# A change to a kernel

A Trainium2 kernel in Tile. Each change is traced through the code before it is run; then its result is given, and at the end why.

## The inputs

From the reference program:

~~~python
D_MODEL = 1024
BATCH = 1
SEQ = 2048
DEPTH = 1
N_MEM = 256
CONV_WIDTH = D_MODEL // 2
CONV_KERNEL = 31
RET_WIDTH = D_MODEL - CONV_WIDTH
RET_HEADS = 4
RET_HEAD_DIM = RET_WIDTH // RET_HEADS
RET_CHUNK = 128
ROPE_BASE = 10000.0
IN_COLS = 2 * CONV_WIDTH + 4 * RET_WIDTH
SPLITS = (CONV_WIDTH, 2 * CONV_WIDTH, 2 * CONV_WIDTH + RET_WIDTH,
          2 * CONV_WIDTH + 2 * RET_WIDTH, 2 * CONV_WIDTH + 3 * RET_WIDTH)
XATTN_HEADS = 4
XATTN_HEAD_DIM = D_MODEL // XATTN_HEADS
D_FF = 4 * D_MODEL
LN_EPS = 1e-5
DN_ALPHA = (2.0 * DEPTH) ** 0.25
DN_BETA = (8.0 * DEPTH) ** -0.25
kernel_name = "deepnorm_conformer_retention_hybrid"
_first_inputs = setup_inputs
_narrow_inputs = setup_inputs
~~~

The reference program's inputs, by name, type and shape:

~~~text
x: float32 [1, 2048, 1024]
mem: float32 [1, 256, 1024]
w_in: float32 [1, 1024, 3072]
conv_w: float32 [1, 31, 512]
conv_b: float32 [1, 512]
conv_ln_g: float32 [1, 512]
conv_ln_b: float32 [1, 512]
ret_gn_g: float32 [1, 512]
ret_gn_b: float32 [1, 512]
w_out: float32 [1, 1024, 1024]
ln1_g: float32 [1, 1024]
ln1_b: float32 [1, 1024]
w_xq: float32 [1, 1024, 1024]
w_xk: float32 [1, 1024, 1024]
w_xv: float32 [1, 1024, 1024]
w_xo: float32 [1, 1024, 1024]
ln2_g: float32 [1, 1024]
ln2_b: float32 [1, 1024]
w_up: float32 [1, 1024, 4096]
w_down: float32 [1, 4096, 1024]
ln3_g: float32 [1, 1024]
ln3_b: float32 [1, 1024]
~~~

## The kernel

This version passes the check below. Parts that the changes do not touch are left out, as marked.

~~~python
import math
from contextlib import ExitStack
import numpy as np
import concourse.bass as bass
import concourse.tile as tile
from concourse import mybir
from concourse.masks import make_identity
from concourse._compat import with_exitstack
F32 = mybir.dt.float32
F32R = mybir.dt.float32r
AF = mybir.ActivationFunctionType
ALU = mybir.AluOpType
PSUM = bass.MemoryType.PSUM
P = 128
D = 1024
S = 2048
KT = D // P
T = 1024
NH = S // T
CW = 512
TAPS = 31
HEADS = 4
HD = 128
NMEM = 256
XH = 4
DFF = 4096
FT = DFF // P
EPS = 1e-5
ALPHA = 2.0 ** 0.25
BUFS = {"X": 16, "Ya": 10, "Yb": 6, "Z": 8, "R": 4, "B": 2, "Ha": 2, "Hb": 3, "Hc": 3}
@with_exitstack
def hybrid_layer(ctx: ExitStack, tc: tile.TileContext, a: dict, out: bass.AP):
    nc = tc.nc
    pe, dve, act, pool, sp = nc.tensor, nc.vector, nc.scalar, nc.gpsimd, nc.sync
    scratch = ctx.enter_context(tc.tile_pool(name="scratch", bufs=1, space=bass.MemoryType.DRAM))
    cu_d = scratch.tile([4, P, S], F32, name="cu_d")
    rt_d = scratch.tile([4, P, S], F32, name="rt_d")
    x1_d = scratch.tile([S, D], F32, name="x1_d")
    x2_d = scratch.tile([S, D], F32, name="x2_d")
    const = ctx.enter_context(tc.tile_pool(name="const", bufs=1))
    small = ctx.enter_context(tc.tile_pool(name="small", bufs=4))
    slots = ctx.enter_context(tc.tile_pool(name="slots", bufs=1))
    psum = ctx.enter_context(tc.tile_pool(name="psum", bufs=1, space=PSUM))
    def sb(tag, shape, name, dtype=F32):
        return slots.tile(shape, dtype, name=name, tag=tag, bufs=BUFS[tag])
    def pp(name, cols=512):
        return psum.tile([P, cols], F32, name=name, tag="p", bufs=3)
    def pt_(name):
        return psum.tile([P, 512], F32, name=name, tag="t", bufs=1)
    def psm(name, cols=512):
        return psum.tile([P, cols], F32, name=name, tag="s", bufs=2)
    def pw(name):
        return psum.tile([P, 1024], F32, name=name, tag="w", bufs=1)
    last_load = [None]
    def follow(ins, other):
        tc.add_manual_dep(ins.ins, other.ins.name,
                          mybir.DependencyInfo(mybir.DependencyClass.NoSync, mybir.DependencyReason.DATA),
                          reason="load order")
    def load(dst, src):
        i = sp.dma_start(dst, src)
        if last_load[0] is not None:
            follow(i, last_load[0])
        last_load[0] = i
        return i
    ident = const.tile([P, P], F32, name="ident")
    make_identity(nc, ident)
    eps_t = const.tile([P, 1], F32, name="eps_t")
    pool.memset(eps_t, EPS)
    mhalf = const.tile([P, 4], F32, name="mhalf")
    pool.memset(mhalf, -0.5)
    def passes(ps, lhi, llo, rhi, rlo, first, last):
        pe.matmul(ps, lhsT=lhi, rhs=rhi, start=first, stop=False)
        pe.matmul(ps, lhsT=lhi, rhs=rlo, start=False, stop=False)
        return pe.matmul(ps, lhsT=llo, rhs=rhi, start=False, stop=last)
    def lo_pool(lo, raw, hi):
        pool.tensor_tensor(lo, raw, hi.bitcast(F32), op=ALU.subtract)
    def lo_dve(lo, raw, hi):
        dve.tensor_tensor(lo, raw, hi.bitcast(F32), op=ALU.subtract)
    def mean_rstd(src, width):
        n = width // 512
        st = small.tile([P, 2, 6], F32, name="st", tag="st")
        for i in range(n):
            dve.bn_stats(st[:, i, :], src[:, i * 512:(i + 1) * 512])
        mv = small.tile([P, 2], F32, name="mv", tag="mv")
        dve.bn_aggr(mv, st[:, :n, :])
        rs = small.tile([P, 1], F32, name="rs", tag="rs")
        pool.tensor_tensor(rs, mv[:, 1:2], eps_t, op=ALU.add)
        pool.tensor_tensor(rs, rs, mhalf[:, :1], op=ALU.pow)
        return mv, rs
    def layer_norm(z, g, b, dst, fast=False):
        mv, rs = mean_rstd(z, D)
        if fast:
            for n in range(2):
                sl = slice(n * 512, (n + 1) * 512)
                dve.scalar_tensor_tensor(z[:, sl], z[:, sl], mv[:, 0:1], g[:, sl], op0=ALU.subtract, op1=ALU.mult)
                dve.scalar_tensor_tensor(z[:, sl], z[:, sl], rs, b[:, sl], op0=ALU.mult, op1=ALU.add)
                sp.dma_start(dst[:, sl], z[:, sl])
            return None
        nb = small.tile([P, 1], F32, name="nb", tag="nb")
        dve.scalar_tensor_tensor(nb, mv[:, 0:1], -1.0, rs, op0=ALU.mult, op1=ALU.mult)
        act.activation(z, z, AF.Identity, scale=rs, bias=nb)
        pool.tensor_tensor(z, z, g, op=ALU.mult)
        dve.tensor_tensor(z, z, b, op=ALU.add)
        return sp.dma_start(dst, z)
    convw = const.tile([P, 4, TAPS], F32, name="convw")
    convb = const.tile([P, 4], F32, name="convb")
    halo = const.tile([P, 4, TAPS - 1], F32, name="halo")
    mask = const.tile([P, P], F32, name="mask")
    vsc = const.tile([P, HEADS], F32, name="vsc")
    epsn = const.tile([P, HEADS], F32, name="epsn")
    gng = const.tile([P, HEADS], F32, name="gng")
    gnb = const.tile([P, HEADS], F32, name="gnb")
    def load_consts():
        load(convw, a["conv_w"])
        load(convb, a["conv_b"])
        load(mask, a["mask"])
        load(vsc, a["vsc"])
        load(epsn, a["epsn"])
        load(gng, a["ret_gn_g"])
        load(gnb, a["ret_gn_b"])
        dve.tensor_scalar(convw, convw, 0.5, None, op0=ALU.mult)
        dve.tensor_scalar(gng, gng, 0.5, None, op0=ALU.mult)
        dve.tensor_scalar(gnb, gnb, 0.5, None, op0=ALU.mult)
    pending = []
    def pump(n):
        for _ in range(min(n, len(pending))):
            pending.pop(0)()
    def queue_conv(h, c, u):
        state = {}
        def first():
            state["acc"] = pw("cacc")
            dve.tensor_scalar(state["acc"], u[:, 0:T], convw[:, c, 0:1], convb[:, c:c + 1],
                              op0=ALU.mult, op1=ALU.add)
        def tap(k):
            dve.scalar_tensor_tensor(state["acc"], u[:, k:k + T], convw[:, c, k:k + 1],
                                     state["acc"], op0=ALU.mult, op1=ALU.add)
        def last():
            tap(TAPS - 1)
            ev = sb("Z", [P, T], "cev")
            act.copy(ev, state["acc"])
            sp.dma_start(cu_d[c, :, h * T:(h + 1) * T], ev)
        pending.append(first)
        for k in range(1, TAPS - 1):
            pending.append(lambda k=k: tap(k))
        pending.append(last)
    def load_x(h, tb, k):
        raw = sb("R", [P, 2, 512], "xraw")
        t0 = h * T + tb * 512
        load(raw, a["xT"][:, k:k + 2, t0:t0 + 512])
        hi = sb("X", [P, 2, 512], "xhi", F32R)
        lo = sb("X", [P, 2, 512], "xlo", F32R)
        act.copy(hi, raw)
        lo_dve(lo, raw, hi)
        return hi, lo
    def load_w(g, k):
        raw = sb("R", [P, 2, 384], "wraw")
        load(raw, a["w_in"][g][:, k:k + 2, :])
        hi = sb("Ya" if k < 6 else "Yb", [P, 2, 384], "whi", F32R)
        lo = sb("Ya" if k < 4 else "Yb", [P, 2, 384], "wlo", F32R)
        act.copy(hi, raw)
        lo_pool(lo, raw, hi)
        return hi, lo
    cd = [(1.0 - 2.0 ** (-5 - i)) ** P for i in range(HEADS)]
    states = sb("Z", [P, 2, HEADS, P], "states")
    later = []
    def tick(mms, flush=False):
        while later:
            cur = later[:]
            later.clear()
            for fn in cur:
                nxt = fn(mms)
                if nxt is not None:
                    later.append(nxt)
            mms = None
            if not flush:
                break
    def behind(ins, mms, at):
        if mms:
            follow(ins, mms[min(at, len(mms) - 1)])
    def head_tile(h, hd, tt, xs, wg, sg, gn):
        xt = xs[tt // 4]
        tk = slice((tt % 4) * P, (tt % 4 + 1) * P)
        gi = h * (T // P) + tt
        aux = sb("Hc", [P, 4, P], "aux")
        sp.dma_start(aux[:, 0:2, :], a["rope"][gi])
        ps = pp("pjh", 384)
        mms = []
        for k in range(KT):
            xh, xl = xt[k // 2]
            wh, wl = wg[k // 2]
            mms.append(passes(ps, xh[:, k % 2, tk], xl[:, k % 2, tk], wh[:, k % 2, :], wl[:, k % 2, :], k == 0, k == KT - 1))
        qk4 = ps[:, 0:256].rearrange("p (g s d) -> p g s d", g=2, s=2)
        rab = sb("Ha", [P, 512], "rab")
        def v4(t):
            return t.rearrange("p (g s d) -> p g s d", g=2, s=2)
        def tab(i):
            return aux[:, i, :].rearrange("p (s d) -> p s d", s=2).unsqueeze(1).broadcast_to([P, 2, 2, 64])
        dve.tensor_tensor(v4(rab[:, 0:256]), qk4, tab(0), op=ALU.mult)
        dve.tensor_tensor(v4(rab[:, 256:512]), qk4[:, :, ::-1, :], tab(1), op=ALU.mult)
        vt = aux[:, 2, :]
        act.activation(vt, ps[:, 256:384], AF.Copy, scale=vsc[:, hd:hd + 1])
        qkb = sb("Hb", [P, 512], "qkb")
        qk, qkT = qkb[:, 0:256], qkb[:, 256:512]
        pool.tensor_tensor(qk, rab[:, 0:256], rab[:, 256:512], op=ALU.add)
        new, old = states[:, gi % 2, hd, :], states[:, (gi + 1) % 2, hd, :]
        sT = aux[:, 3, :]
        j = tt % 4
        if j == 0:
            gn["yr"] = sb("B", [P, 2, 512], "yr")
            gn["bst"] = small.tile([P, 4, 6], F32, name="bst", tag="bst")
            gn["mv"] = small.tile([P, 4, 2], F32, name="mv4", tag="mv4")
        yr, bst, mv4 = gn["yr"], gn["bst"], gn["mv"]
        ysb = yr[:, 0, :]
        def s1(mms):
            pt = pt_("pt")
            behind(pe.transpose(pt[:, 0:P], qk[:, 0:P], ident), mms, 4)
            pe.transpose(pt[:, P:2 * P], qk[:, P:2 * P], ident)
            act.copy(qkT, pt[:, 0:256])
            psW = psm("psW", P)
            behind(pe.matmul(psW, lhsT=qk[:, P:2 * P], rhs=vt, start=True, stop=True), mms, 5)
            if gi == 0:
                act.copy(new, psW)
            else:
                dve.scalar_tensor_tensor(new, old, cd[hd], psW, op0=ALU.mult, op1=ALU.add)
            psS = psm("psS", P)
            behind(pe.matmul(psS, lhsT=qkT[:, P:2 * P], rhs=qkT[:, 0:P], start=True, stop=True), mms, 7)
            dve.scalar_tensor_tensor(sT, psS, 1.0 / cd[hd], mask, op0=ALU.mult, op1=ALU.mult)
            return s2
        def s2(mms):
            psY = psm("psY", P)
            behind(pe.matmul(psY, lhsT=sT, rhs=vt, start=True, stop=gi == 0), mms, 2)
            if gi:
                pe.matmul(psY, lhsT=qkT[:, 0:P], rhs=old, start=False, stop=True)
            act.copy(ysb[:, j * P:(j + 1) * P], psY)
            dve.bn_stats(bst[:, j, :], ysb[:, j * P:(j + 1) * P])
            dve.bn_aggr(mv4[:, j, :], bst[:, j, :])
            if j < 3:
                return None
            rs4 = small.tile([P, 4], F32, name="rs4", tag="rs4")
            pool.tensor_tensor(rs4, mv4[:, :, 1], epsn[:, hd:hd + 1].broadcast_to([P, 4]), op=ALU.add)
            pool.tensor_tensor(rs4, rs4, mhalf, op=ALU.pow)
            for i in range(4):
                y = ysb[:, i * P:(i + 1) * P]
                dve.tensor_scalar(y, y, mv4[:, i, 0:1], rs4[:, i:i + 1], op0=ALU.subtract, op1=ALU.mult)
            return s3
        def s3(mms):
            pyt = pt_("pyt")
            for i in range(4):
                t = pe.transpose(pyt[:, i * P:(i + 1) * P], ysb[:, i * P:(i + 1) * P], ident)
                if i == 0:
                    behind(t, mms, 1)
            r = yr[:, 1, :]
            act.activation(r, pyt, AF.Identity, scale=gng[:, hd:hd + 1], bias=gnb[:, hd:hd + 1])
            tb = tt // 4
            pool.tensor_tensor(r, r, sg[:, tb * 512:(tb + 1) * 512], op=ALU.mult)
            t0 = h * T + tb * 512
            sp.dma_start(rt_d[hd, :, t0:t0 + 512], r)
        tick(mms)
        later.append(s1)
    KP = range(0, KT, 2)
    groups = [(h, c, part) for h in range(NH) for c in range(4) for part in range(2)]
    wq = {}
    def load_group(i):
        if i < len(groups):
            h, c, part = groups[i]
            wq[i] = [load_w(c + 4 * part, k) for k in KP]
    xs = [[], []]
    wq[0] = []
    for k in KP:
        xs[0].append(load_x(0, 0, k))
        wq[0].append(load_w(0, k))
    load_consts()
    xs[1] = [load_x(0, 1, k) for k in KP]
    load_group(1)
    nxs = None
    for gi, (h, c, part) in enumerate(groups):
        wg = wq.pop(gi)
        if part == 0:
            u = sb("Z", [P, TAPS - 1 + T], "u")
            if h == 0:
                pool.memset(u[:, :TAPS - 1], 0.0)
            else:
                pool.tensor_copy(u[:, :TAPS - 1], halo[:, c, :])
            sg = sb("Z", [P, T], "sg")
            for tb in range(2):
                ps = [pp("pj") for _ in range(3)]
                th = sb("Z", [P, 2, 512], "th")
                o = TAPS - 1 + tb * 512
                mms = []
                def proj(j, k):
                    wh, wl = wg[k // 2]
                    xh, xl = xs[tb][k // 2]
                    w = slice(j * P, (j + 1) * P)
                    mms.append(passes(ps[j], wh[:, k % 2, w], wl[:, k % 2, w], xh[:, k % 2, :], xl[:, k % 2, :],
                                      k == 0, k == KT - 1))
                if gi == 0 and tb == 0:
                    for k in range(KT):
                        for j in (1, 0, 2):
                            proj(j, k)
                else:
                    for j in (1, 0, 2):
                        for k in range(KT):
                            proj(j, k)
                act.activation(th[:, 0, :], ps[1], AF.Tanh, scale=0.5)
                dve.scalar_tensor_tensor(u[:, o:o + 512], th[:, 0, :], 1.0, ps[0], op0=ALU.add, op1=ALU.mult)
                act.activation(th[:, 1, :], ps[2], AF.Tanh, scale=0.5)
                dve.scalar_tensor_tensor(sg[:, tb * 512:(tb + 1) * 512], th[:, 1, :], 1.0, ps[2],
                                         op0=ALU.add, op1=ALU.mult)
                tick(mms)
                if tb == 0:
                    load_group(gi + 2)
                pump(8)
            if h + 1 < NH:
                pool.tensor_copy(halo[:, c, :], u[:, T:T + TAPS - 1])
            pump(TAPS)
            queue_conv(h, c, u)
        else:
            gn = {}
            for tt in range(T // P):
                head_tile(h, c, tt, xs, wg, sg, gn)
                if tt == 3 and c == 3 and h + 1 < NH:
                    nxs = [[load_x(h + 1, tb, k) for k in KP] for tb in range(2)]
                if tt == 3:
                    load_group(gi + 2)
                pump(2)
            if nxs is not None:
                xs, nxs = nxs, None
    wout = {}
    def load_out(k):
        raw = sb("R", [P, D], "worw")
        load(raw, a["w_out"][k])
        hi = sb("X", [P, D], "wohi", F32R)
        lo = sb("X", [P, D], "wolo", F32R)
        act.copy(hi, raw)
        (lo_pool if k % 2 else lo_dve)(lo, raw, hi)
        wout[k] = (hi, lo)
    def bcast(tag, names, width):
        t = sb(tag, [P, len(names), width], "bc_" + names[0])
        for i, n in enumerate(names):
            load(t[:, i, :], a[n].partition_broadcast(P))
        return [t[:, i, :] for i in range(len(names))]
    order = [4, 5, 6, 7, 0, 1, 2, 3]
    for k in order:
        load_out(k)
    clg, clb = bcast("Ya", ["conv_ln_g", "conv_ln_b"], CW)
    blk = {}
    ready = {}
    def prep_b(tt, mms=None):
        if tt % 2 == 0:
            t0 = tt * P
            for nm, src in (("c", cu_d), ("r", rt_d)):
                blk[nm] = sb("Ya", [P, 4, 256], nm + "blk")
                load(blk[nm], src[:, :, t0:t0 + 256].rearrange("c p t -> p c t"))
        cblk, rblk = blk["c"], blk["r"]
        tk = slice((tt % 2) * P, (tt % 2 + 1) * P)
        xr = sb("Z", [P, D], "xr")
        load(xr, a["x"][tt * P:(tt + 1) * P, :])
        hhi = sb("Yb", [P, KT, P], "hhi", F32R)
        hlo = sb("Yb", [P, KT, P], "hlo", F32R)
        act.copy(hhi[:, 4:8, :], rblk[:, :, tk])
        lo_pool(hlo[:, 4:8, :], rblk[:, :, tk], hhi[:, 4:8, :])
        pt = pt_("bt")
        for c in range(4):
            t = pe.transpose(pt[:, c * P:(c + 1) * P], cblk[:, c, tk], ident)
            if c == 0:
                behind(t, mms, 2)
        mv, rs = mean_rstd(pt, CW)
        z = sb("Ha", [P, CW], "z")
        dve.scalar_tensor_tensor(z, pt, mv[:, 0:1], clg, op0=ALU.subtract, op1=ALU.mult)
        dve.scalar_tensor_tensor(z, z, rs, clb, op0=ALU.mult, op1=ALU.add)
        th = sb("Hb", [P, CW], "thb")
        act.activation(th, z, AF.Tanh, scale=0.5)
        dve.scalar_tensor_tensor(z, th, 1.0, z, op0=ALU.add, op1=ALU.mult)
        ready[tt] = (xr, hhi, hlo, z)
    def prep_b2(tt, mms):
        xr, hhi, hlo, z = ready[tt]
        pb = psm("bt2")
        for c in range(4):
            t = pe.transpose(pb[:, c * P:(c + 1) * P], z[:, c * P:(c + 1) * P], ident)
            if c == 0:
                behind(t, mms, 5)
        h2 = hhi[:, 0:4, :].rearrange("p c t -> p (c t)")
        l2 = hlo[:, 0:4, :].rearrange("p c t -> p (c t)")
        act.mul(h2, pb, 0.5)
        dve.scalar_tensor_tensor(l2, pb, 0.5, h2.bitcast(F32), op0=ALU.mult, op1=ALU.subtract)
    def out_b(tt):
        xr, hhi, hlo, _ = ready.pop(tt)
        z1 = sb("Z", [P, D], "z1")
        for n in range(2):
            ps = pp("po")
            sl = slice(n * 512, (n + 1) * 512)
            mms = []
            for i, k in enumerate(order):
                whi, wlo = wout[k]
                mms.append(passes(ps, hhi[:, k, :], hlo[:, k, :], whi[:, sl], wlo[:, sl], i == 0, i == KT - 1))
            if n == 0 and tt + 2 < NT:
                prep_b(tt + 2, mms)
            if n == 0 and tt + 1 < NT and tt >= 1:
                prep_b2(tt + 1, mms)
            dve.scalar_tensor_tensor(z1[:, sl], xr[:, sl], ALPHA, ps, op0=ALU.mult, op1=ALU.add)
        layer_norm(z1, l1g, l1b, x1_d[tt * P:(tt + 1) * P, :])
    NT = S // P
    prep_b(0)
    tick(None, flush=True)
    prep_b2(0, None)
    prep_b(1)
    prep_b2(1, None)
    l1g, l1b = [bcast("B", [n], D)[0] for n in ("ln1_g", "ln1_b")]
    mem = []
    def load_mem():
        for k in range(0, KT, 4):
            raw = sb("R", [P, 4, NMEM], "mraw")
            load(raw, a["memT"][:, k:k + 4, :])
            hi = sb("Ya", [P, 4, NMEM], "mhi", F32R)
            lo = sb("Ya", [P, 4, NMEM], "mlo", F32R)
            act.copy(hi, raw)
            lo_pool(lo, raw, hi)
            mem.append((hi, lo))
    def load_c(w, i, dve_lo):
        raw = sb("R", [P, D], "craw")
        load(raw, a[w][i])
        hi = sb("Yb", [P, D], "chi", F32R)
        lo = sb("Yb", [P, D], "clo", F32R)
        act.copy(hi, raw)
        (lo_dve if dve_lo else lo_pool)(lo, raw, hi)
        return hi, lo
    cw = []
    for tt in range(NT):
        out_b(tt)
        pump(6)
        if tt == 6:
            pump(len(pending))
        if tt == NT - 4:
            load_mem()
            cw.append(load_c("w_xk", 0, False))
    kvT = {}
    for nm, w in (("k", "w_xk"), ("v", "w_xv")):
        tl = []
        for ct in range(KT):
# ... lines 440 to 444 left out
                tl.append((sb("Z", [P, 4, NMEM], "thi", F32R), sb("Z", [P, 4, NMEM], "tlo", F32R)))
# ... lines 446 to 455 left out
    for hd in range(XH):
# ... lines 457 to 473 left out
    def vo_tile(name):
        i = 2 * len(vo) + (name == "vol")
        return sb("Ya" if i < 10 else "Yb", [P, D], name, F32R)
    vh = [[("Ha", "Ha"), ("Hb", "Hc")], [("Hb", "Hb"), ("Hc", "Hc")]]
    for hd in range(XH):
# ... lines 479 to 488 left out
        for n in range(2):
# ... lines 490 to 498 left out
            for mt in range(2):
# ... lines 500 to 505 left out
                act.copy(outs[mt][0][:, sl], ps)
                lo_dve(outs[mt][1][:, sl], ps, outs[mt][0][:, sl])
    stage = {}
    probs = {}
    def d_in(tt, mms):
        xr = sb("Z", [P, D], "xd")
        load(xr, x1_d[tt * P:(tt + 1) * P, :])
        hi = sb("R", [P, KT, P], "dhi", F32R)
        lo = sb("R", [P, KT, P], "dlo", F32R)
        for g in range(2):
            pt = (pt_ if g else psm)("dt")
            for c in range(4):
                o = (g * 4 + c) * P
                t = pe.transpose(pt[:, c * P:(c + 1) * P], xr[:, o:o + P], ident)
                if c == 0:
                    behind(t, mms, 4 * g)
            hs = hi[:, g * 4:(g + 1) * 4, :].rearrange("p c t -> p (c t)")
            act.copy(hs, pt)
            lo_dve(lo[:, g * 4:(g + 1) * 4, :].rearrange("p c t -> p (c t)"), pt, hs)
        stage[tt] = (xr, hi, lo)
    def d_score(tt, n, ps):
        xr, hi, lo = stage[tt]
        mms = []
        sl = slice(n * 512, (n + 1) * 512)
        for k in range(KT):
            qh, ql = qk_t[k // 2, n]
            mms.append(passes(ps[:, sl], hi[:, k, :], lo[:, k, :], qh[:, k % 2, :], ql[:, k % 2, :],
                              k == 0, k == KT - 1))
        return mms
    def d_soft(tt, n, ps, pr, mx, sm):
        sl = slice(n * 512, (n + 1) * 512)
        h2 = slice(2 * n, 2 * n + 2)
        dve.tensor_reduce(mx[:, h2], ps[:, sl].rearrange("p (h m) -> p h m", h=2), op=ALU.max,
                          axis=mybir.AxisListType.X)
        dve.tensor_scalar(mx[:, h2], mx[:, h2], -1.0 / 16.0, None, op0=ALU.mult)
        for i in range(2):
            hd = 2 * n + i
            ms = slice(hd * NMEM, (hd + 1) * NMEM)
            act.activation(pr[:, ms], ps[:, ms], AF.Exp, scale=1.0 / 16.0,
                           bias=mx[:, hd:hd + 1], accum_out=sm[:, hd:hd + 1])
        dve.reciprocal(sm[:, h2], sm[:, h2])
        for i in range(2):
            hd = 2 * n + i
            ms = slice(hd * NMEM, (hd + 1) * NMEM)
            dve.tensor_scalar(pr[:, ms], pr[:, ms], sm[:, hd:hd + 1], None, op0=ALU.mult)
    ph = [[("Ha", "Ha"), ("Hb", "Hb")], [("Hb", "Hc"), ("Hc", "Hc")]]
    def d_probs(tt, mms):
        pr = probs[tt]
        parts = []
        for g in range(2):
            pt = (psm if g else pt_)("dp")
            for c in range(4):
                o = (g * 4 + c) * P
                t = pe.transpose(pt[:, c * P:(c + 1) * P], pr[:, o:o + P], ident)
                if c == 0:
                    behind(t, mms, 4 * g)
            ta, tb_ = ph[tt % 2][g]
            hi = sb(ta, [P, 512], "phi", F32R)
            lo = sb(tb_, [P, 512], "plo", F32R)
            act.copy(hi, pt)
            lo_dve(lo, pt, hi)
            parts.append((hi, lo))
        probs[tt] = parts
    def d_out(tt):
        xr = stage.pop(tt)[0]
        parts = probs.pop(tt)
        z2 = sb("Z", [P, D], "z2")
        for n in range(2):
            ps = pp("po")
            sl = slice(n * 512, (n + 1) * 512)
            for k in range(KT):
                hi, lo = parts[k // 4]
                c = slice((k % 4) * P, (k % 4 + 1) * P)
                passes(ps, hi[:, c], lo[:, c], vo[k][0][:, sl], vo[k][1][:, sl], k == 0, k == KT - 1)
            dve.scalar_tensor_tensor(z2[:, sl], xr[:, sl], ALPHA, ps, op0=ALU.mult, op1=ALU.add)
        return layer_norm(z2, l2g, l2b, x2_d[tt * P:(tt + 1) * P, :])
    d_in(0, None)
    d_in(1, None)
    l2g, l2b = [bcast("B", [n], D)[0] for n in ("ln2_g", "ln2_b")]
    stores = {}
    for tt in range(NT + 1):
        if tt < NT:
            pr = sb("Z", [P, D], "pr")
            sm = small.tile([P, XH], F32, name="sm", tag="sm")
            mx = small.tile([P, XH], F32, name="mx", tag="mx")
            ps = pw("psc")
            mm0 = d_score(tt, 0, ps)
            d_soft(tt, 0, ps, pr, mx, sm)
            if tt >= 1:
                d_probs(tt - 1, mm0)
            mm1 = d_score(tt, 1, ps)
            d_soft(tt, 1, ps, pr, mx, sm)
            probs[tt] = pr
            if tt + 2 < NT:
                d_in(tt + 2, mm1)
        else:
            d_probs(tt - 1, None)
        if tt >= 1:
            stores[tt - 1] = d_out(tt - 1)
    blocks = [[0, 1]] + [list(range(f, f + 3)) for f in range(2, FT, 3)]
    xT = {}
    first_load = [True]
    def eload(dst, src):
        i = load(dst, src)
        if first_load[0]:
            follow(i, stores[NT - 3])
            first_load[0] = False
    def prep(h, tb):
        tl = [(sb("X", [P, 2, 512], "ehi", F32R), sb("X", [P, 2, 512], "elo", F32R)) for _ in KP]
        for i in range(0, 4, 2):
# ... lines 616 to 621 left out
            for kp in range(KT // 2):
                pt = (psm if kp % 2 else pt_)("et")
                p3 = pt.rearrange("p (c t) -> p c t", c=2)
                for c in range(2):
                    for j in range(2):
                        o = (2 * kp + c) * P
                        pe.transpose(p3[:, c, j * P:(j + 1) * P], xr[j][:, o:o + P], ident)
                hs = tl[kp][0][:, :, i * P:(i + 2) * P]
                act.copy(hs, p3)
                lo_dve(tl[kp][1][:, :, i * P:(i + 2) * P], p3, hs)
        xT[h, tb] = tl
    hT = {}
    upw = {}
    def load_up(h, f, tag="Ya"):
        raw = sb("R", [P, D], "uraw")
        eload(raw, a["w_up"][f])
        hi = sb(tag, [P, KT, P], "uhi", F32R)
        lo = sb(tag, [P, KT, P], "ulo", F32R)
        h2, l2 = hi.rearrange("p k m -> p (k m)"), lo.rearrange("p k m -> p (k m)")
        act.copy(h2, raw)
        lo_pool(l2, raw, h2)
        upw[h, f] = (hi, lo)
    def up(h, f, slot):
        hi, lo = upw.pop((h, f))
# ... lines 646 to 652 left out
        for tb in range(2):
# ... lines 654 to 666 left out
    def load_down(h, f):
        raw = sb("R", [P, D], "nraw")
        eload(raw, a["w_down"][f])
        hi = sb("Ya", [P, D], "nhi", F32R)
        lo = sb("Ya", [P, D], "nlo", F32R)
        act.copy(hi, raw)
        lo_pool(lo, raw, hi)
        wdn[h, f] = (hi, lo)
    acc = {}
    def load_acc(h):
        for tt in range(8):
            t0 = h * T + tt * P
            acc[h, tt] = sb("Z", [P, D], "acc")
            i = sp.dma_start(acc[h, tt], x2_d[t0:t0 + P, :])
            follow(i, stores[NT - 1])
    def down(h, fs, first, last):
        for tt in range(8):
            z = acc[h, tt]
# ... lines 685 to 700 left out
    NB = len(blocks)
    seq = [(h, f, i) for h in range(NH) for fs in blocks for i, f in enumerate(fs)]
# ... lines 703 to 749 left out
_ORDER = ["x", "xT", "memT", "w_in", "conv_w", "conv_b", "conv_ln_g", "conv_ln_b", "ret_gn_g", "ret_gn_b",
          "w_out", "ln1_g", "ln1_b", "w_xq", "w_xk", "w_xv", "w_xo", "ln2_g", "ln2_b", "w_up", "w_down",
          "ln3_g", "ln3_b", "rope", "mask", "vsc", "epsn"]
def kernel(**inputs):
# ... lines 754 to 756 left out
    def tiles(w, cols):
        return w.reshape(KT, P, -1, cols).transpose(2, 1, 0, 3)
    w_in = v["w_in"][0].reshape(KT, P, 6, 4, P)
    groups = [w_in[:, :, [0, 1, 5], c] for c in range(4)] + [w_in[:, :, [2, 3, 4], c] for c in range(4)]
# ... lines 761 to 782 left out
    for n in _ORDER:
        arr = np.ascontiguousarray(lay[n])
        arrays[f"in_{n}_dram"] = arr
        aps[n] = nc.dram_tensor(f"in_{n}_dram", arr.shape, mybir.dt.from_np(arr.dtype), kind="ExternalInput").ap()
    out = nc.dram_tensor("out_0_dram", (S, D), F32, kind="ExternalOutput").ap()
# ... lines 788 to 792 left out
~~~

## The check

Each version is built for the chip and then run in the instruction-level simulator with its race detector on. The run must end, and the outputs must be finite and agree with the reference within bounds. A version can fail by a data race, a semaphore race, a deadlock, NaN or inf, wrong values, a read of memory that it has not written, or a refusal by the build. The simulator fills memory that was never written with NaN and refuses most reads of bytes that still belong to an earlier tile. Tile gives a tile its slot at its first write; tiles of one tag take their slots in the order in which the code first writes them, while other ready work may be reordered; a deadlock over slots is found when the kernel is built. The race detector takes semaphore waits and drains, with what follows from them, as order. Queue order serves between TensorE's matmuls and transposes, except in the row-tile case below; on another engine it does not order a compute instruction's write after an earlier compute instruction's read, whatever the distance. It also counts as data races, when nothing orders them, two engines on one PSUM bank and 32-partition quadrant, reads included; two matmuls from different row tiles of one tiling mode into one bank and quadrant; and two Pool instructions in which different Q7 cores both read or both write the same 16 partitions, the cores being counted from each operand's start partition. A wait on an engine's compute instruction covers its earlier compute instructions. Most reads of SBUF or PSUM bytes last written under another tensor's name are refused, padding included.

## Change 1, to the kernel above

~~~diff
--- before.py
+++ after.py
@@ -68,10 +68,29 @@
     pool.memset(eps_t, EPS)
     mhalf = const.tile([P, 4], F32, name="mhalf")
     pool.memset(mhalf, -0.5)
+    pe_last = [None]
+    pinned = [False]
+    def pin(ins):
+        if pinned[0]:
+            if pe_last[0] is not None:
+                follow(ins, pe_last[0])
+            pe_last[0] = ins
+    def matmul(ps, lhsT, rhs, start, stop):
+        pin(pe.matmul(ps, lhsT=lhsT, rhs=rhs, start=start, stop=stop))
+    def transpose(dst, src):
+        pin(pe.transpose(dst, src, ident))
     def passes(ps, lhi, llo, rhi, rlo, first, last):
-        pe.matmul(ps, lhsT=lhi, rhs=rhi, start=first, stop=False)
-        pe.matmul(ps, lhsT=lhi, rhs=rlo, start=False, stop=False)
-        return pe.matmul(ps, lhsT=llo, rhs=rhi, start=False, stop=last)
+        matmul(ps, lhi, rhi, first, False)
+        matmul(ps, lhi, rlo, False, False)
+        matmul(ps, llo, rhi, False, last)
+    def run(units, hooks):
+        hooks = sorted(hooks, key=lambda q: q[0])
+        for i, unit in enumerate(units):
+            while hooks and hooks[0][0] <= i:
+                hooks.pop(0)[1]()
+            unit()
+        for _, fn in hooks:
+            fn()
     def lo_pool(lo, raw, hi):
         pool.tensor_tensor(lo, raw, hi.bitcast(F32), op=ALU.subtract)
     def lo_dve(lo, raw, hi):
@@ -163,32 +182,22 @@
     cd = [(1.0 - 2.0 ** (-5 - i)) ** P for i in range(HEADS)]
     states = sb("Z", [P, 2, HEADS, P], "states")
     later = []
-    def tick(mms, flush=False):
-        while later:
-            cur = later[:]
-            later.clear()
-            for fn in cur:
-                nxt = fn(mms)
-                if nxt is not None:
-                    later.append(nxt)
-            mms = None
-            if not flush:
-                break
-    def behind(ins, mms, at):
-        if mms:
-            follow(ins, mms[min(at, len(mms) - 1)])
-    def head_tile(h, hd, tt, xs, wg, sg, gn):
+    def stages():
+        cur = later[:]
+        later.clear()
+        return cur
+    def head_tile(h, hd, tt, xs, wg, sg, gn, extra):
         xt = xs[tt // 4]
         tk = slice((tt % 4) * P, (tt % 4 + 1) * P)
         gi = h * (T // P) + tt
         aux = sb("Hc", [P, 4, P], "aux")
         sp.dma_start(aux[:, 0:2, :], a["rope"][gi])
         ps = pp("pjh", 384)
-        mms = []
-        for k in range(KT):
+        def unit(k):
             xh, xl = xt[k // 2]
             wh, wl = wg[k // 2]
-            mms.append(passes(ps, xh[:, k % 2, tk], xl[:, k % 2, tk], wh[:, k % 2, :], wl[:, k % 2, :], k == 0, k == KT - 1))
+            passes(ps, xh[:, k % 2, tk], xl[:, k % 2, tk], wh[:, k % 2, :], wl[:, k % 2, :], k == 0, k == KT - 1)
+        run([lambda k=k: unit(k) for k in range(KT)], stages() + extra)
         qk4 = ps[:, 0:256].rearrange("p (g s d) -> p g s d", g=2, s=2)
         rab = sb("Ha", [P, 512], "rab")
         def v4(t):
@@ -211,120 +220,52 @@
             gn["mv"] = small.tile([P, 4, 2], F32, name="mv4", tag="mv4")
         yr, bst, mv4 = gn["yr"], gn["bst"], gn["mv"]
         ysb = yr[:, 0, :]
-        def s1(mms):
+        def s1():
             pt = pt_("pt")
-            behind(pe.transpose(pt[:, 0:P], qk[:, 0:P], ident), mms, 4)
-            pe.transpose(pt[:, P:2 * P], qk[:, P:2 * P], ident)
+            transpose(pt[:, 0:P], qk[:, 0:P])
+            transpose(pt[:, P:2 * P], qk[:, P:2 * P])
             act.copy(qkT, pt[:, 0:256])
             psW = psm("psW", P)
-            behind(pe.matmul(psW, lhsT=qk[:, P:2 * P], rhs=vt, start=True, stop=True), mms, 5)
+            matmul(psW, qk[:, P:2 * P], vt, True, True)
             if gi == 0:
                 act.copy(new, psW)
             else:
                 dve.scalar_tensor_tensor(new, old, cd[hd], psW, op0=ALU.mult, op1=ALU.add)
+        def s2():
             psS = psm("psS", P)
-            behind(pe.matmul(psS, lhsT=qkT[:, P:2 * P], rhs=qkT[:, 0:P], start=True, stop=True), mms, 7)
+            matmul(psS, qkT[:, P:2 * P], qkT[:, 0:P], True, True)
             dve.scalar_tensor_tensor(sT, psS, 1.0 / cd[hd], mask, op0=ALU.mult, op1=ALU.mult)
-            return s2
-        def s2(mms):
+            later.append((2, s3))
+        def s3():
             psY = psm("psY", P)
-            behind(pe.matmul(psY, lhsT=sT, rhs=vt, start=True, stop=gi == 0), mms, 2)
+            matmul(psY, sT, vt, True, gi == 0)
             if gi:
-                pe.matmul(psY, lhsT=qkT[:, 0:P], rhs=old, start=False, stop=True)
+                matmul(psY, qkT[:, 0:P], old, False, True)
             act.copy(ysb[:, j * P:(j + 1) * P], psY)
             dve.bn_stats(bst[:, j, :], ysb[:, j * P:(j + 1) * P])
             dve.bn_aggr(mv4[:, j, :], bst[:, j, :])
             if j < 3:
-                return None
+                return
             rs4 = small.tile([P, 4], F32, name="rs4", tag="rs4")
             pool.tensor_tensor(rs4, mv4[:, :, 1], epsn[:, hd:hd + 1].broadcast_to([P, 4]), op=ALU.add)
             pool.tensor_tensor(rs4, rs4, mhalf, op=ALU.pow)
             for i in range(4):
                 y = ysb[:, i * P:(i + 1) * P]
                 dve.tensor_scalar(y, y, mv4[:, i, 0:1], rs4[:, i:i + 1], op0=ALU.subtract, op1=ALU.mult)
-            return s3
-        def s3(mms):
+            later.append((6, s4))
+        def s4():
             pyt = pt_("pyt")
             for i in range(4):
-                t = pe.transpose(pyt[:, i * P:(i + 1) * P], ysb[:, i * P:(i + 1) * P], ident)
-                if i == 0:
-                    behind(t, mms, 1)
+                transpose(pyt[:, i * P:(i + 1) * P], ysb[:, i * P:(i + 1) * P])
             r = yr[:, 1, :]
             act.activation(r, pyt, AF.Identity, scale=gng[:, hd:hd + 1], bias=gnb[:, hd:hd + 1])
             tb = tt // 4
             pool.tensor_tensor(r, r, sg[:, tb * 512:(tb + 1) * 512], op=ALU.mult)
             t0 = h * T + tb * 512
             sp.dma_start(rt_d[hd, :, t0:t0 + 512], r)
-        tick(mms)
-        later.append(s1)
-    KP = range(0, KT, 2)
-    groups = [(h, c, part) for h in range(NH) for c in range(4) for part in range(2)]
-    wq = {}
-    def load_group(i):
-        if i < len(groups):
-            h, c, part = groups[i]
-            wq[i] = [load_w(c + 4 * part, k) for k in KP]
-    xs = [[], []]
-    wq[0] = []
-    for k in KP:
-        xs[0].append(load_x(0, 0, k))
-        wq[0].append(load_w(0, k))
-    load_consts()
-    xs[1] = [load_x(0, 1, k) for k in KP]
-    load_group(1)
-    nxs = None
-    for gi, (h, c, part) in enumerate(groups):
-        wg = wq.pop(gi)
-        if part == 0:
-            u = sb("Z", [P, TAPS - 1 + T], "u")
-            if h == 0:
-                pool.memset(u[:, :TAPS - 1], 0.0)
-            else:
-                pool.tensor_copy(u[:, :TAPS - 1], halo[:, c, :])
-            sg = sb("Z", [P, T], "sg")
-            for tb in range(2):
-                ps = [pp("pj") for _ in range(3)]
-                th = sb("Z", [P, 2, 512], "th")
-                o = TAPS - 1 + tb * 512
-                mms = []
-                def proj(j, k):
-                    wh, wl = wg[k // 2]
-                    xh, xl = xs[tb][k // 2]
-                    w = slice(j * P, (j + 1) * P)
-                    mms.append(passes(ps[j], wh[:, k % 2, w], wl[:, k % 2, w], xh[:, k % 2, :], xl[:, k % 2, :],
-                                      k == 0, k == KT - 1))
-                if gi == 0 and tb == 0:
-                    for k in range(KT):
-                        for j in (1, 0, 2):
-                            proj(j, k)
-                else:
-                    for j in (1, 0, 2):
-                        for k in range(KT):
-                            proj(j, k)
-                act.activation(th[:, 0, :], ps[1], AF.Tanh, scale=0.5)
-                dve.scalar_tensor_tensor(u[:, o:o + 512], th[:, 0, :], 1.0, ps[0], op0=ALU.add, op1=ALU.mult)
-                act.activation(th[:, 1, :], ps[2], AF.Tanh, scale=0.5)
-                dve.scalar_tensor_tensor(sg[:, tb * 512:(tb + 1) * 512], th[:, 1, :], 1.0, ps[2],
-                                         op0=ALU.add, op1=ALU.mult)
-                tick(mms)
-                if tb == 0:
-                    load_group(gi + 2)
-                pump(8)
-            if h + 1 < NH:
-                pool.tensor_copy(halo[:, c, :], u[:, T:T + TAPS - 1])
-            pump(TAPS)
-            queue_conv(h, c, u)
-        else:
-            gn = {}
-            for tt in range(T // P):
-                head_tile(h, c, tt, xs, wg, sg, gn)
-                if tt == 3 and c == 3 and h + 1 < NH:
-                    nxs = [[load_x(h + 1, tb, k) for k in KP] for tb in range(2)]
-                if tt == 3:
-                    load_group(gi + 2)
-                pump(2)
-            if nxs is not None:
-                xs, nxs = nxs, None
+        later.append((4, s1))
+        later.append((8, s2))
+    NT = S // P
     wout = {}
     def load_out(k):
         raw = sb("R", [P, D], "worw")
@@ -340,30 +281,27 @@
             load(t[:, i, :], a[n].partition_broadcast(P))
         return [t[:, i, :] for i in range(len(names))]
     order = [4, 5, 6, 7, 0, 1, 2, 3]
-    for k in order:
-        load_out(k)
-    clg, clb = bcast("Ya", ["conv_ln_g", "conv_ln_b"], CW)
     blk = {}
     ready = {}
-    def prep_b(tt, mms=None):
+    clgb = []
+    def load_b(tt):
         if tt % 2 == 0:
             t0 = tt * P
             for nm, src in (("c", cu_d), ("r", rt_d)):
-                blk[nm] = sb("Ya", [P, 4, 256], nm + "blk")
-                load(blk[nm], src[:, :, t0:t0 + 256].rearrange("c p t -> p c t"))
-        cblk, rblk = blk["c"], blk["r"]
-        tk = slice((tt % 2) * P, (tt % 2 + 1) * P)
+                blk[nm, tt] = blk[nm, tt + 1] = sb("Ya", [P, 4, 256], nm + "blk")
+                load(blk[nm, tt], src[:, :, t0:t0 + 256].rearrange("c p t -> p c t"))
         xr = sb("Z", [P, D], "xr")
         load(xr, a["x"][tt * P:(tt + 1) * P, :])
+        ready[tt] = [xr]
+    def prep_b(tt):
+        cblk, rblk = blk.pop(("c", tt)), blk.pop(("r", tt))
+        clg, clb = clgb
+        tk = slice((tt % 2) * P, (tt % 2 + 1) * P)
+        pt = pt_("bt")
+        for c in range(4):
+            transpose(pt[:, c * P:(c + 1) * P], cblk[:, c, tk])
         hhi = sb("Yb", [P, KT, P], "hhi", F32R)
         hlo = sb("Yb", [P, KT, P], "hlo", F32R)
-        act.copy(hhi[:, 4:8, :], rblk[:, :, tk])
-        lo_pool(hlo[:, 4:8, :], rblk[:, :, tk], hhi[:, 4:8, :])
-        pt = pt_("bt")
-        for c in range(4):
-            t = pe.transpose(pt[:, c * P:(c + 1) * P], cblk[:, c, tk], ident)
-            if c == 0:
-                behind(t, mms, 2)
         mv, rs = mean_rstd(pt, CW)
         z = sb("Ha", [P, CW], "z")
         dve.scalar_tensor_tensor(z, pt, mv[:, 0:1], clg, op0=ALU.subtract, op1=ALU.mult)
@@ -371,41 +309,45 @@
         th = sb("Hb", [P, CW], "thb")
         act.activation(th, z, AF.Tanh, scale=0.5)
         dve.scalar_tensor_tensor(z, th, 1.0, z, op0=ALU.add, op1=ALU.mult)
-        ready[tt] = (xr, hhi, hlo, z)
-    def prep_b2(tt, mms):
+        act.copy(hhi[:, 4:8, :], rblk[:, :, tk])
+        lo_pool(hlo[:, 4:8, :], rblk[:, :, tk], hhi[:, 4:8, :])
+        ready[tt] += [hhi, hlo, z]
+    def prep_b2(tt):
         xr, hhi, hlo, z = ready[tt]
         pb = psm("bt2")
         for c in range(4):
-            t = pe.transpose(pb[:, c * P:(c + 1) * P], z[:, c * P:(c + 1) * P], ident)
-            if c == 0:
-                behind(t, mms, 5)
+            transpose(pb[:, c * P:(c + 1) * P], z[:, c * P:(c + 1) * P])
         h2 = hhi[:, 0:4, :].rearrange("p c t -> p (c t)")
         l2 = hlo[:, 0:4, :].rearrange("p c t -> p (c t)")
         act.mul(h2, pb, 0.5)
         dve.scalar_tensor_tensor(l2, pb, 0.5, h2.bitcast(F32), op0=ALU.mult, op1=ALU.subtract)
-    def out_b(tt):
+    def out_b(tt, hooks):
         xr, hhi, hlo, _ = ready.pop(tt)
         z1 = sb("Z", [P, D], "z1")
-        for n in range(2):
-            ps = pp("po")
+        ps = [pp("po") for _ in range(2)]
+        def unit(n, i):
             sl = slice(n * 512, (n + 1) * 512)
-            mms = []
-            for i, k in enumerate(order):
-                whi, wlo = wout[k]
-                mms.append(passes(ps, hhi[:, k, :], hlo[:, k, :], whi[:, sl], wlo[:, sl], i == 0, i == KT - 1))
-            if n == 0 and tt + 2 < NT:
-                prep_b(tt + 2, mms)
-            if n == 0 and tt + 1 < NT and tt >= 1:
-                prep_b2(tt + 1, mms)
-            dve.scalar_tensor_tensor(z1[:, sl], xr[:, sl], ALPHA, ps, op0=ALU.mult, op1=ALU.add)
+            k = order[i]
+            whi, wlo = wout[k]
+            passes(ps[n], hhi[:, k, :], hlo[:, k, :], whi[:, sl], wlo[:, sl], i == 0, i == KT - 1)
+            if i == KT - 1:
+                dve.scalar_tensor_tensor(z1[:, sl], xr[:, sl], ALPHA, ps[n], op0=ALU.mult, op1=ALU.add)
+        if tt == 0:
+            seq = [(n, i) for q in range(2) for n in range(2) for i in range(4 * q, 4 * q + 4)]
+        else:
+            seq = [(n, i) for n in range(2) for i in range(KT)]
+        run([lambda q=q: unit(*q) for q in seq], hooks)
         layer_norm(z1, l1g, l1b, x1_d[tt * P:(tt + 1) * P, :])
-    NT = S // P
-    prep_b(0)
-    tick(None, flush=True)
-    prep_b2(0, None)
-    prep_b(1)
-    prep_b2(1, None)
-    l1g, l1b = [bcast("B", [n], D)[0] for n in ("ln1_g", "ln1_b")]
+    def start_b():
+        for k in order[:4]:
+            load_out(k)
+        clgb.extend(bcast("Ya", ["conv_ln_g", "conv_ln_b"], CW))
+        load_b(0)
+        load_b(1)
+        for k in order[4:]:
+            load_out(k)
+    def tail_hooks(tt):
+        return {5: [(5, lambda: prep_b(0))], 7: [(1, lambda: prep_b2(0))]}.get(tt, [])
     mem = []
     def load_mem():
         for k in range(0, KT, 4):
@@ -424,15 +366,92 @@
         act.copy(hi, raw)
         (lo_dve if dve_lo else lo_pool)(lo, raw, hi)
         return hi, lo
+    KP = range(0, KT, 2)
+    groups = [(h, c, part) for h in range(NH) for c in range(4) for part in range(2)]
+    wq = {}
+    def load_group(i):
+        if i < len(groups):
+            h, c, part = groups[i]
+            wq[i] = [load_w(c + 4 * part, k) for k in KP]
+    xs = [[], []]
+    wq[0] = []
+    for k in KP:
+        xs[0].append(load_x(0, 0, k))
+        wq[0].append(load_w(0, k))
+    load_consts()
+    xs[1] = [load_x(0, 1, k) for k in KP]
+    load_group(1)
+    nxs = None
+    pinned[0] = True
+    for gi, (h, c, part) in enumerate(groups):
+        wg = wq.pop(gi)
+        if part == 0:
+            u = sb("Z", [P, TAPS - 1 + T], "u")
+            if h == 0:
+                pool.memset(u[:, :TAPS - 1], 0.0)
+            else:
+                pool.tensor_copy(u[:, :TAPS - 1], halo[:, c, :])
+            sg = sb("Z", [P, T], "sg")
+            for tb in range(2):
+                ps = [pp("pj") for _ in range(3)]
+                th = sb("Z", [P, 2, 512], "th")
+                o = TAPS - 1 + tb * 512
+                def proj(j, k):
+                    wh, wl = wg[k // 2]
+                    xh, xl = xs[tb][k // 2]
+                    w = slice(j * P, (j + 1) * P)
+                    passes(ps[j], wh[:, k % 2, w], wl[:, k % 2, w], xh[:, k % 2, :], xl[:, k % 2, :],
+                           k == 0, k == KT - 1)
+                if gi == 0 and tb == 0:
+                    seq = [(j, k) for k in range(KT) for j in (1, 0, 2)]
+                else:
+                    seq = [(j, k) for j in (1, 0, 2) for k in range(KT)]
+                run([lambda q=q: proj(*q) for q in seq], stages())
+                act.activation(th[:, 0, :], ps[1], AF.Tanh, scale=0.5)
+                dve.scalar_tensor_tensor(u[:, o:o + 512], th[:, 0, :], 1.0, ps[0], op0=ALU.add, op1=ALU.mult)
+                act.activation(th[:, 1, :], ps[2], AF.Tanh, scale=0.5)
+                dve.scalar_tensor_tensor(sg[:, tb * 512:(tb + 1) * 512], th[:, 1, :], 1.0, ps[2],
+                                         op0=ALU.add, op1=ALU.mult)
+                if tb == 0:
+                    load_group(gi + 2)
+                pump(8)
+            if h + 1 < NH:
+                pool.tensor_copy(halo[:, c, :], u[:, T:T + TAPS - 1])
+            pump(TAPS)
+            queue_conv(h, c, u)
+        else:
+            gn = {}
+            for tt in range(T // P):
+                last = h == NH - 1 and c == 3
+                head_tile(h, c, tt, xs, wg, sg, gn, tail_hooks(tt) if last else [])
+                if last and tt == 4:
+                    start_b()
+                if tt == 3 and c == 3 and h + 1 < NH:
+                    nxs = [[load_x(h + 1, tb, k) for k in KP] for tb in range(2)]
+                if tt == 3:
+                    load_group(gi + 2)
+                pump(2)
+            if nxs is not None:
+                xs, nxs = nxs, None
+    l1g, l1b = [bcast("B", [n], D)[0] for n in ("ln1_g", "ln1_b")]
     cw = []
     for tt in range(NT):
-        out_b(tt)
+        hooks = stages()
+        if tt + 2 < NT:
+            load_b(tt + 2)
+            hooks.append((2 if tt else 12, lambda tt=tt: prep_b(tt + 2)))
+        if tt == 0:
+            hooks.append((1, lambda: prep_b(1)))
+        if tt + 1 < NT:
+            hooks.append((9, lambda tt=tt: prep_b2(tt + 1)))
+        out_b(tt, hooks)
         pump(6)
         if tt == 6:
             pump(len(pending))
         if tt == NT - 4:
             load_mem()
             cw.append(load_c("w_xk", 0, False))
+    pinned[0] = False
     kvT = {}
     for nm, w in (("k", "w_xk"), ("v", "w_xv")):
         tl = []
@@ -507,31 +526,28 @@
                 lo_dve(outs[mt][1][:, sl], ps, outs[mt][0][:, sl])
     stage = {}
     probs = {}
-    def d_in(tt, mms):
+    def d_load(tt):
         xr = sb("Z", [P, D], "xd")
         load(xr, x1_d[tt * P:(tt + 1) * P, :])
         hi = sb("R", [P, KT, P], "dhi", F32R)
         lo = sb("R", [P, KT, P], "dlo", F32R)
-        for g in range(2):
-            pt = (pt_ if g else psm)("dt")
-            for c in range(4):
-                o = (g * 4 + c) * P
-                t = pe.transpose(pt[:, c * P:(c + 1) * P], xr[:, o:o + P], ident)
-                if c == 0:
-                    behind(t, mms, 4 * g)
-            hs = hi[:, g * 4:(g + 1) * 4, :].rearrange("p c t -> p (c t)")
-            act.copy(hs, pt)
-            lo_dve(lo[:, g * 4:(g + 1) * 4, :].rearrange("p c t -> p (c t)"), pt, hs)
         stage[tt] = (xr, hi, lo)
-    def d_score(tt, n, ps):
+    def d_in(tt, g):
         xr, hi, lo = stage[tt]
-        mms = []
+        pt = (pt_ if g else psm)("dt")
+        for c in range(4):
+            o = (g * 4 + c) * P
+            transpose(pt[:, c * P:(c + 1) * P], xr[:, o:o + P])
+        hs = hi[:, g * 4:(g + 1) * 4, :].rearrange("p c t -> p (c t)")
+        act.copy(hs, pt)
+        lo_dve(lo[:, g * 4:(g + 1) * 4, :].rearrange("p c t -> p (c t)"), pt, hs)
+    def d_score(tt, n, ps, hooks):
+        xr, hi, lo = stage[tt]
         sl = slice(n * 512, (n + 1) * 512)
-        for k in range(KT):
+        def unit(k):
             qh, ql = qk_t[k // 2, n]
-            mms.append(passes(ps[:, sl], hi[:, k, :], lo[:, k, :], qh[:, k % 2, :], ql[:, k % 2, :],
-                              k == 0, k == KT - 1))
-        return mms
+            passes(ps[:, sl], hi[:, k, :], lo[:, k, :], qh[:, k % 2, :], ql[:, k % 2, :], k == 0, k == KT - 1)
+        run([lambda k=k: unit(k) for k in range(KT)], hooks)
     def d_soft(tt, n, ps, pr, mx, sm):
         sl = slice(n * 512, (n + 1) * 512)
         h2 = slice(2 * n, 2 * n + 2)
@@ -549,26 +565,21 @@
             ms = slice(hd * NMEM, (hd + 1) * NMEM)
             dve.tensor_scalar(pr[:, ms], pr[:, ms], sm[:, hd:hd + 1], None, op0=ALU.mult)
     ph = [[("Ha", "Ha"), ("Hb", "Hb")], [("Hb", "Hc"), ("Hc", "Hc")]]
-    def d_probs(tt, mms):
-        pr = probs[tt]
-        parts = []
-        for g in range(2):
-            pt = (psm if g else pt_)("dp")
-            for c in range(4):
-                o = (g * 4 + c) * P
-                t = pe.transpose(pt[:, c * P:(c + 1) * P], pr[:, o:o + P], ident)
-                if c == 0:
-                    behind(t, mms, 4 * g)
-            ta, tb_ = ph[tt % 2][g]
-            hi = sb(ta, [P, 512], "phi", F32R)
-            lo = sb(tb_, [P, 512], "plo", F32R)
-            act.copy(hi, pt)
-            lo_dve(lo, pt, hi)
-            parts.append((hi, lo))
-        probs[tt] = parts
+    def d_probs(tt, g):
+        pr, parts = probs[tt]
+        pt = (psm if g else pt_)("dp")
+        for c in range(4):
+            o = (g * 4 + c) * P
+            transpose(pt[:, c * P:(c + 1) * P], pr[:, o:o + P])
+        ta, tb_ = ph[tt % 2][g]
+        hi = sb(ta, [P, 512], "phi", F32R)
+        lo = sb(tb_, [P, 512], "plo", F32R)
+        act.copy(hi, pt)
+        lo_dve(lo, pt, hi)
+        parts.append((hi, lo))
     def d_out(tt):
         xr = stage.pop(tt)[0]
-        parts = probs.pop(tt)
+        parts = probs.pop(tt)[1]
         z2 = sb("Z", [P, D], "z2")
         for n in range(2):
             ps = pp("po")
@@ -579,29 +590,34 @@
                 passes(ps, hi[:, c], lo[:, c], vo[k][0][:, sl], vo[k][1][:, sl], k == 0, k == KT - 1)
             dve.scalar_tensor_tensor(z2[:, sl], xr[:, sl], ALPHA, ps, op0=ALU.mult, op1=ALU.add)
         return layer_norm(z2, l2g, l2b, x2_d[tt * P:(tt + 1) * P, :])
-    d_in(0, None)
-    d_in(1, None)
+    for tt in range(2):
+        d_load(tt)
+        for g in range(2):
+            d_in(tt, g)
     l2g, l2b = [bcast("B", [n], D)[0] for n in ("ln2_g", "ln2_b")]
     stores = {}
+    pinned[0] = True
     for tt in range(NT + 1):
+        ph0 = [(3, lambda: d_probs(tt - 1, 0)), (5, lambda: d_probs(tt - 1, 1))] if tt else []
         if tt < NT:
             pr = sb("Z", [P, D], "pr")
             sm = small.tile([P, XH], F32, name="sm", tag="sm")
             mx = small.tile([P, XH], F32, name="mx", tag="mx")
             ps = pw("psc")
-            mm0 = d_score(tt, 0, ps)
+            d_score(tt, 0, ps, ph0)
             d_soft(tt, 0, ps, pr, mx, sm)
-            if tt >= 1:
-                d_probs(tt - 1, mm0)
-            mm1 = d_score(tt, 1, ps)
+            hooks = []
+            if tt + 2 < NT:
+                d_load(tt + 2)
+                hooks = [(3, lambda: d_in(tt + 2, 0)), (5, lambda: d_in(tt + 2, 1))]
+            d_score(tt, 1, ps, hooks)
             d_soft(tt, 1, ps, pr, mx, sm)
-            probs[tt] = pr
-            if tt + 2 < NT:
-                d_in(tt + 2, mm1)
+            probs[tt] = (pr, [])
         else:
-            d_probs(tt - 1, None)
+            run([], ph0)
         if tt >= 1:
             stores[tt - 1] = d_out(tt - 1)
+    pinned[0] = False
     blocks = [[0, 1]] + [list(range(f, f + 3)) for f in range(2, FT, 3)]
     xT = {}
     first_load = [True]
@@ -625,7 +641,7 @@
                 for c in range(2):
                     for j in range(2):
                         o = (2 * kp + c) * P
-                        pe.transpose(p3[:, c, j * P:(j + 1) * P], xr[j][:, o:o + P], ident)
+                        transpose(p3[:, c, j * P:(j + 1) * P], xr[j][:, o:o + P])
                 hs = tl[kp][0][:, :, i * P:(i + 2) * P]
                 act.copy(hs, p3)
                 lo_dve(tl[kp][1][:, :, i * P:(i + 2) * P], p3, hs)
~~~

### Trace

1. The diff, hunk by hunk.
 - Helpers: `pin` chains PE instructions by NoSync edges while `pinned[0]` is set. `matmul`, `transpose`, `passes` (now returning nothing) and `run` (hooks at unit positions) are new.
 - `tick`/`behind` become `stages()`. `head_tile` runs hooks among its 8 units. s1..s3 become s1..s4, over tags t, s, B, small.
 - Phase A's loop moves below the phase B helpers.
 - Phase B: `load_b` is split from `prep_b`. `prep_b` writes Yb after the transposes, and `out_b` takes hooks and two `po` tiles.
 - `start_b` runs phase B loads (X, R, Ya, Z) inside the last group, and `tail_hooks` runs `prep_b(0)` and `prep_b2(0)` there. `tick(None, flush=True)` is removed.
 - `l1g, l1b` are loaded into tag B right after phase A, followed by the new phase B loop.
 - Phase D: `d_load`, `d_in(tt, g)`, `d_score` with hooks, `d_probs(tt, g)`; PE is pinned.
 - `prep` uses `transpose`.

2. Are new names defined before use? `clgb` is filled in `start_b` after tt=4 of the last group, and `prep_b(0)` runs in tt=5. `ready[0]` is `[xr]` from `load_b(0)`, then gains three entries, so `xr, hhi, hlo, z = ready[tt]` unpacks. The lambdas over `tt` run in the same trip. In `head_tile`, `t` was only a local of the old s3. These close.

3. Tag X (16 slots) at `start_b`. xs[0] (8 tiles) is last read at tt=3, and xs[1] (8 tiles) at tt=7. `load_out` for order[:4] writes 8 tiles and fits. The next 8 wait for tt=7. Can tt=5..7 depend on them? Their four raws take the four R slots. Head tiles load `aux` by plain `sp.dma_start`, outside the `load` chain. `prep_b(0)` needs the blk loads, which stand before order[4:] in the chain. Ready ACT work may pass the blocked copy. No cycle here.

4. Tag Ya (10): group 15 holds 5 (hi at k=0,2,4; lo at k=0,2), plus clg/clb 1 and blk 2, giving 8. Tag Yb (6): group 15 holds 3, plus hhi/hlo of tile 0, giving 5. In `out_b(0)`, hook 1 brings tile 1 (4 live with group 15 gone) and hook 12 brings tile 2 (6). In a middle trip, tt, tt+1 and tt+2 hold 6. At tt=13, chi/clo plus tiles 13 and 14 fill it, and tile 15's copies wait for `out_b(13)`. The PE transposes of `prep_b(15)` do not need hhi, and pt is freed through z. The count holds.

5. Tag Z (8): during the tail, states, u, sg, xr0 and xr1 make 5. In `out_b(0)`, xr2 and z1 make 7. The conv queue has 31 items; 16 are pumped in the last group, 6 at tt=0, 6 at tt=1 and the last 3 at tt=2, where cev appears. `load_b(8)` at tt=6 comes after cev's store is traced, so cu_d's second half is written first. Program order fits.

6. PSUM: tags p 3, t 1, s 2, w 2 banks, so 8 in all. `out_b` takes two `po` of three. s1's psW and s2's psS share tag s, two slots, with `bt2`. Each is evacuated by an ACT or DVE instruction with no later PE dependency, so pinned order can proceed.

7. Tag B (2 slots), where the flush was removed. Who holds B when `l1g, l1b` are loaded? `gn["yr"] = sb("B", ...)` is made at j=0, and its first write is `act.copy(ysb...)` in s3. Tracing stages: tile t appends `(4, s1)` and `(8, s2)`, run in trip t+1. s2 appends `(2, s3)`, run in t+2. For j=3, s3 appends `(6, s4)`, run in t+3. For the last group:
 - Tiles 0..3: s4 comes in trip 6, so that yr is free.
 - Tiles 4..7: the first write is tile 4's s3 in trip 6. Tile 7's s1/s2 run in `out_b(0)`, s3 in `out_b(1)` and s4 in `out_b(2)`. s4 reads `yr[:, 0, :]`, writes `yr[:, 1, :]` and stores it to rt_d.
 The second yr is thus held until `out_b(2)`'s s4. Then `l1g, l1b = [bcast("B", [n], D)[0] ...]` first-writes two more B tiles: yr, l1g, l1b are three for two slots. l1g takes the slot of the first yr. l1b must wait for s4's store in `out_b(2)`.

8. Is that wait harmless, as in step 3? `bcast` uses `load`, which adds `follow(i, last_load[0])`, so every later `load` is scheduled after l1b's. At tt=0 the loop calls `load_b(2)`: cblk, rblk and xr of tile 2, all behind l1b in the chain. `out_b(0)` then receives hook `(12, prep_b(2))`, whose first PE work is `transpose(pt[...], cblk[:, c, tk])` on blk["c", 2], filled by that load.

9. Could PE pass this transpose and reach s4? `pinned[0] = True` spans phases A and B, so `pin` makes each PE instruction follow the previous one. In that chain the order is: `prep_b(2)` transposes (`out_b(0)`, position 12), the rest of `out_b(0)`, tile 7's s3 matmul (`out_b(1)`), s4's four transposes (`out_b(2)`, position 6). s4 cannot be scheduled ahead of `prep_b(2)`.

10. The cycle: the l1b load waits for release of yr; yr waits for s4 in `out_b(2)`; s4's transposes follow `prep_b(2)`'s on PE; those need cblk(2); that load follows the l1b load. Can any link be loosened? Could l1b be placed ahead of yr in tag order? No: yr's first write is traced in trip 6, before the loads. Is BUFS["B"] raised? The diff leaves it at 2. Does `stages()` drain everything in `out_b(0)`? No: it copies `later` once, and an entry appended during `run` stays for the next trip. The old code closed this with `tick(None, flush=True)` before the l1 loads. Nothing replaces it.

11. Remaining places. Phase D: `probs[tt]` is a tuple with a list, `d_probs` halves fill it in order, and `d_load(tt+2)` takes R tiles. With tt and tt+1 holding 4 R slots, the dhi of tt+2 is first written by the hook's `act.copy` at position 3 of `d_score(tt, 1)`, while tt is read until position 7. The hook's transposes need only xr, and the second hook's dt has a free bank, so the copy may wait. In group g=0, however, pt (tag s) is held until that copy, and g=1 uses tag t; PE then finishes units 3..7 without them. No cycle. Lines in `prep`, `down` and the tail are left out and not judged.

12. Weighing: the slot cycle of step 10 rests wholly on printed lines and does not depend on timing. It is met while the schedule is built, before any race or value could be seen. The forecast is a deadlock over B slots, with the l1b load, `prep_b(2)` and s4 waiting on one another.

Verdict before the run: it deadlocks (chance of passing: 4 in 100).

### Result

The version deadlocked.

~~~text
DeadlockException: Deadlock detected!
Tile bc_ln1_b_5624 (needed by I-5625, InstDMACopy from kernel.py::60) is waiting for a slot of tag 'B' of pool 'slots' (bufs=2); all of that tag's slots are held by bc_ln1_g_5622, yr_5361.
If the tiles on a line above must be live at the same time, raise bufs= for their tag or give some of them another tag.
  line 804, in kernel: with tile.TileContext(nc) as tc:
~~~

## Trying a fix

Step 10 found it: bc_ln1_b_5624 is the third claim on tag 'B' (bufs=2), beside bc_ln1_g_5622 and yr_5361, whose s4 sits in `out_b(2)`. The deferred stages must be drained before the ln1 loads; a third B slot would cost space.

~~~diff
--- before.py
+++ after.py
@@ -434,4 +434,6 @@
             if nxs is not None:
                 xs, nxs = nxs, None
+    while later:
+        run([], stages())
     l1g, l1b = [bcast("B", [n], D)[0] for n in ("ln1_g", "ln1_b")]
     cw = []
~~~

Three rounds drain tile 6's s3 with tile 7's s1 and s2, then tile 7's s3, then s4, all pinned ahead of `prep_b(2)`. Both yr tiles can then be released without any load behind l1b. The early release of sg and states only eases Z. The counts recounted for X, Ya, Yb, R and PSUM still close. The risk left is a fault in phases B or D that the build error hid, since neither has yet been simulated. Chance of passing: 82 in 100.

The patched version passed the check.

The run confirms that the B wait is gone and that the phase B and D lines build and pass unchanged; the patched version was not run on a chip. The patch cures the fault. It gives up one overlap: tile 6's s3 and the last tile's stages no longer run among the matmuls of `out_b(0)` to `out_b(2)` but in one pinned stretch before them. The other hooks stay. Raising `BUFS["B"]` to 3 is another place, untested, and the space for it is not shown.

## Why change 1 failed

The rule is that a tile waiting for a slot also holds back whatever is ordered behind its first write, so the slot's last reader must not need any of that. Here two NoSync orders close the cycle: `load` chains the DMAs, and `pin` chains the PE instructions. The slot limit comes from the message; the rest of the cycle comes from the code. The earlier kernel was protected by `tick(None, flush=True)` before the B loads, with no pinned PE order.

On a chip. The build stops while the instructions are being ordered, so no program exists and nothing reaches a chip.

The trace in hindsight. Steps 7 to 10 decided it, and they hold. Step 5's queue also recounts: 31 items, 16 pumped in the last group, then 6, 6 and 3. The message settles only the B wait. The patched version confirms that the remaining tags and phase D build, since those lines are unchanged there. No second fault was named, and the finding used no left-out lines.

To carry over. When a change defers the last reader of a slot or adds an order, list what is ordered behind the first write of the next tile of that tag, as the chained loads are here. Then check that neither that reader nor anything ordered ahead of it, such as a pinned instruction, needs that tile or anything on the list.
